# Layer-0 mixer: the gain-and-bias rebuild of the residual stream is moved later and split by token tile

A Trainium2 kernel in Tile, reviewed for correctness before it was run.

## The reference

~~~python
import math
import jax, jax.numpy as jnp
from jax import lax
import numpy as np
D_MODEL = 1024
BATCH = 1
SEQ = 256
DEPTH = 2
D_CONV = D_MODEL
D_HYENA = D_MODEL
N_BRANCHES = 2
CONV_WIDTH = 3
HYENA_ORDER = 2
N_DIRECTIONS = 2
POS_BANDS = 16
POS_EMB_DIM = 1 + 2 * POS_BANDS
FILTER_HIDDEN = 64
DECAY_TARGET = 1e-2
FAST_DECAY_PCT = 0.3
SLOW_DECAY_PCT = 1.5
PROJ_COLS = 3 * D_CONV + (HYENA_ORDER + 1) * D_HYENA + N_BRANCHES * D_MODEL
D_FF = 2816
N_EXPERTS = 8
TOP_K = 2
D_FF_EXPERT = 3584
N_DENSE = (DEPTH + 1) // 2
N_MOE = DEPTH // 2
DEEPNORM_ALPHA = (2 * DEPTH) ** 0.25
DEEPNORM_BETA = (8 * DEPTH) ** -0.25
LN_EPS = 1e-5
kernel_name = "hybrid_shortconv_hyena_moe_deepnorm_encoder"
def layer_norm(x, g, b):
    xf = x.astype(jnp.float32)
    mu = jnp.mean(xf, axis=-1, keepdims=True)
    var = jnp.mean(jnp.square(xf - mu), axis=-1, keepdims=True)
    return ((xf - mu) * lax.rsqrt(var + LN_EPS)).astype(x.dtype) * g + b
def dwconv3_centred(u, w):
    up = jnp.pad(u, ((0, 0), (1, 1), (0, 0)))
    return up[:, :-2] * w[0] + up[:, 1:-1] * w[1] + up[:, 2:] * w[2]
def hyena_pos_features(L):
    t = jnp.linspace(0.0, 1.0, L, dtype=jnp.float32)[:, None]
    bands = jnp.linspace(1e-4, POS_BANDS - 1, POS_BANDS, dtype=jnp.float32)[None, :]
    w = (2.0 * math.pi / L) * jnp.arange(L, dtype=jnp.float32)[:, None]
    ang = bands * w
    return jnp.concatenate([t, jnp.cos(ang), -jnp.sin(ang)], axis=-1), t
def decay_window(t):
    max_decay = math.log(DECAY_TARGET) / FAST_DECAY_PCT
    min_decay = math.log(DECAY_TARGET) / SLOW_DECAY_PCT
    deltas = jnp.linspace(min_decay, max_decay, D_HYENA, dtype=jnp.float32)
    return jnp.exp(-t * jnp.abs(deltas)[None, :])
def implicit_filters(L, w1, b1, freq, w2, b2, w3):
    f32 = jnp.float32
    z, t = hyena_pos_features(L)
    fr = freq.astype(f32)
    h = jnp.sin(fr * (z @ w1.astype(f32) + b1.astype(f32)))
    h = jnp.sin(fr * (h @ w2.astype(f32) + b2.astype(f32)))
    h = (h @ w3.astype(f32)).reshape(L, N_DIRECTIONS, D_HYENA)
    h = h * decay_window(t)[:, None, :]
    h = h * lax.rsqrt(jnp.sum(jnp.square(h), axis=0, keepdims=True) + 1e-6)
    return h[:, 0], h[:, 1]
def bidirectional_fft_conv(u, k_fwd, k_bwd):
    L = u.shape[1]
    n = 2 * L
    kern = jnp.concatenate([k_fwd, jnp.zeros_like(k_fwd[:1]), k_bwd[:0:-1]], axis=0)
    kf = jnp.fft.rfft(kern, n=n, axis=0)
    uf = jnp.fft.rfft(u.astype(jnp.float32), n=n, axis=1)
    y = jnp.fft.irfft(uf * kf[None], n=n, axis=1)[:, :L]
    return y.astype(u.dtype)
def hybrid_mixer(x, w_in, conv_a_w, conv_h_w, conv_h_b, flt_w1, flt_b1, flt_freq, flt_w2, flt_b2, flt_w3,
                 hyena_bias, w_a_out, w_h_out, w_o):
    proj = jnp.einsum('bsd,dp->bsp', x, w_in)
    a_b, a_c, a_u, h_in, gate_logits = jnp.split(
        proj, [D_CONV, 2 * D_CONV, 3 * D_CONV, 3 * D_CONV + (HYENA_ORDER + 1) * D_HYENA], axis=-1)
    y_a = a_b * dwconv3_centred(a_c * a_u, conv_a_w)
    h_in = dwconv3_centred(h_in, conv_h_w) + conv_h_b
    h_v, h_x1, h_x0 = jnp.split(h_in, HYENA_ORDER + 1, axis=-1)
    k_fwd, k_bwd = implicit_filters(x.shape[1], flt_w1, flt_b1, flt_freq, flt_w2, flt_b2, flt_w3)
    z = h_v * h_x1
    z = bidirectional_fft_conv(z, k_fwd, k_bwd) + z * hyena_bias
    y_h = h_x0 * z
    g_a, g_h = jnp.split(jax.nn.sigmoid(gate_logits), N_BRANCHES, axis=-1)
    merged = (g_a * jnp.einsum('bsc,cd->bsd', y_a, w_a_out)
              + g_h * jnp.einsum('bsc,cd->bsd', y_h, w_h_out))
    return jnp.einsum('bsd,de->bse', merged, w_o)
def swiglu(x, w1, w3, w2):
    return (jax.nn.silu(x @ w1) * (x @ w3)) @ w2
def moe_swiglu(x, router, w1, w3, w2):
    bsz, seq, d = x.shape
    xt = x.reshape(bsz * seq, d)
    logits = (xt @ router).astype(jnp.float32)
    top_vals, top_idx = lax.top_k(logits, TOP_K)
    top_w = jax.nn.softmax(top_vals, axis=-1)
    combine = jnp.einsum('tk,tke->te', top_w,
                         jax.nn.one_hot(top_idx, N_EXPERTS, dtype=jnp.float32)).astype(x.dtype)
    y = jnp.zeros_like(xt)
    for e in range(N_EXPERTS):
        y = y + combine[:, e:e + 1] * swiglu(xt, w1[e], w3[e], w2[e])
    return y.reshape(bsz, seq, d)
def setup_inputs(seed: int = 0) -> dict:
    key = jax.random.key(seed)
    ks = iter(jax.random.split(key, 32))
    def nrm(shape, scale):
        return jax.random.normal(next(ks), shape, jnp.float32) * scale
    D = D_MODEL
    return {
        "x": nrm((BATCH, SEQ, D), 1.0),
        "ln_in_g": 1.0 + nrm((D,), 0.01),
        "ln_in_b": nrm((D,), 0.01),
        "w_in": nrm((DEPTH, D, PROJ_COLS), D ** -0.5),
        "conv_a_w": nrm((DEPTH, CONV_WIDTH, D_CONV), CONV_WIDTH ** -0.5),
        "conv_h_w": nrm((DEPTH, CONV_WIDTH, (HYENA_ORDER + 1) * D_HYENA), CONV_WIDTH ** -0.5),
        "conv_h_b": nrm((DEPTH, (HYENA_ORDER + 1) * D_HYENA), 0.01),
        "flt_w1": nrm((DEPTH, POS_EMB_DIM, FILTER_HIDDEN), POS_EMB_DIM ** -0.5),
        "flt_b1": nrm((DEPTH, FILTER_HIDDEN), 0.01),
        "flt_freq": 1.0 + nrm((DEPTH, FILTER_HIDDEN), 0.01),
        "flt_w2": nrm((DEPTH, FILTER_HIDDEN, FILTER_HIDDEN), FILTER_HIDDEN ** -0.5),
        "flt_b2": nrm((DEPTH, FILTER_HIDDEN), 0.01),
        "flt_w3": nrm((DEPTH, FILTER_HIDDEN, N_DIRECTIONS * D_HYENA), FILTER_HIDDEN ** -0.5),
        "hyena_bias": nrm((DEPTH, D_HYENA), 1.0),
        "w_a_out": nrm((DEPTH, D_CONV, D), D_CONV ** -0.5),
        "w_h_out": nrm((DEPTH, D_HYENA, D), D_HYENA ** -0.5),
        "w_o": nrm((DEPTH, D, D), DEEPNORM_BETA * D ** -0.5),
        "ln_mix_g": 1.0 + nrm((DEPTH, D), 0.01),
        "ln_mix_b": nrm((DEPTH, D), 0.01),
        "ffn_w1": nrm((N_DENSE, D, D_FF), D ** -0.5),
        "ffn_w3": nrm((N_DENSE, D, D_FF), D ** -0.5),
        "ffn_w2": nrm((N_DENSE, D_FF, D), DEEPNORM_BETA * D_FF ** -0.5),
        "moe_router": nrm((N_MOE, D, N_EXPERTS), D ** -0.5),
        "moe_w1": nrm((N_MOE, N_EXPERTS, D, D_FF_EXPERT), D ** -0.5),
        "moe_w3": nrm((N_MOE, N_EXPERTS, D, D_FF_EXPERT), D ** -0.5),
        "moe_w2": nrm((N_MOE, N_EXPERTS, D_FF_EXPERT, D), DEEPNORM_BETA * D_FF_EXPERT ** -0.5),
        "ln_ffn_g": 1.0 + nrm((DEPTH, D), 0.01),
        "ln_ffn_b": nrm((DEPTH, D), 0.01),
    }
def reference(x, ln_in_g, ln_in_b, w_in, conv_a_w, conv_h_w, conv_h_b, flt_w1, flt_b1, flt_freq, flt_w2, flt_b2,
              flt_w3, hyena_bias, w_a_out, w_h_out, w_o, ln_mix_g, ln_mix_b, ffn_w1, ffn_w3, ffn_w2, moe_router,
              moe_w1, moe_w3, moe_w2, ln_ffn_g, ln_ffn_b):
    h = layer_norm(x, ln_in_g, ln_in_b)
    for l in range(DEPTH):
        mix = hybrid_mixer(h, w_in[l], conv_a_w[l], conv_h_w[l], conv_h_b[l], flt_w1[l], flt_b1[l], flt_freq[l],
                           flt_w2[l], flt_b2[l], flt_w3[l], hyena_bias[l], w_a_out[l], w_h_out[l], w_o[l])
        h = layer_norm(DEEPNORM_ALPHA * h + mix, ln_mix_g[l], ln_mix_b[l])
        j = l // 2
        if l % 2 == 0:
            f = swiglu(h, ffn_w1[j], ffn_w3[j], ffn_w2[j])
        else:
            f = moe_swiglu(h, moe_router[j], moe_w1[j], moe_w3[j], moe_w2[j])
        h = layer_norm(DEEPNORM_ALPHA * h + f, ln_ffn_g[l], ln_ffn_b[l])
    return h
_drawn_inputs = setup_inputs
def setup_inputs(seed=0):
    import zlib
    import numpy as np
    out = dict(_drawn_inputs(seed))
    spreads = {}
    factors = {'ln_in_g': 3.069,
     'ln_in_b': 3.227,
     'conv_h_b': 4.553,
     'flt_b1': 5.908,
     'flt_freq': 8.0,
     'flt_b2': 4.606,
     'ln_mix_g': 3.035,
     'ln_mix_b': 2.723,
     'ln_ffn_g': 3.389,
     'ln_ffn_b': 3.378}
    for name, (base, spread) in spreads.items():
        noise = np.random.default_rng([zlib.crc32(name.encode()), seed]).standard_normal(out[name].shape)
        drawn = base * np.exp(spread * noise) if base else spread * noise
        out[name] = __import__('jax').numpy.asarray(drawn.astype(out[name].dtype))
    for name, factor in factors.items():
        out[name] = (out[name] * factor).astype(out[name].dtype)
    return out
~~~

## The kernel before

This version passed the check below.

Parts that the change does not touch are left out, as marked.

~~~python
import math
from contextlib import ExitStack
import numpy as np
import concourse.bass as bass
import concourse.tile as tile
from concourse import mybir
from concourse.bass import ds
F32 = mybir.dt.float32
F32R = mybir.dt.float32r
BF16 = mybir.dt.bfloat16
I32 = mybir.dt.int32
U32 = mybir.dt.uint32
AF = mybir.ActivationFunctionType
ALU = mybir.AluOpType
P = 128
S = 256
D = 1024
KT = D // P
DEPTH = 2
N_LN = 1 + 2 * DEPTH
NF = 22
NE = 8
NG = 7
NX = 2
NB = 7
NH = 6
HALF = 1024
CAP = 96
LEAN = {"ranks": (0, 1, 5, 2, 6, 3, 4, 7), "wide": (1, 2, 3, 4), "units": ((0,), (1, 2), (3, 4), (5,), (6, 7))}
FULL = {"ranks": (0, 6, 1, 2, 7, 3, 4, 5), "wide": (0, 1, 2, 3, 4, 5), "units": ((0,), (1, 2), (3, 4), (5,), (6,), (7,))}
ALPHA = (2 * DEPTH) ** 0.25
LN_EPS = 1e-5
MAGIC = 12582912.0
TWO_PI = 2.0 * math.pi
# ... lines 35 to 38 left out
PI_F = float(np.nextafter(np.float32(math.pi), np.float32(0)))
V_LN = 0
V_CAW = V_LN + N_LN * 2 * KT
V_CHW = V_CAW + DEPTH * 3 * 8
V_CHB = V_CHW + DEPTH * 3 * 24
V_BIAS = V_CHB + DEPTH * 24
V_RT = V_BIAS + DEPTH * 8
V_N = V_RT + KT * NE
A_ORDER = [(j, w) for j in range(4) for w in range(3)]
class Weights:
    def __init__(self, tc, nc, wt_pool, hl_pool, nbuf, ahead):
# ... lines 50 to 53 left out
        self.tc, self.after = tc, ()
        self.ins = []
        self.halved = ()
        self.whole = None
        self.free = [(lambda: wt_pool.tile([P, 2048], F32, name="wt"), True)] * nbuf
# ... lines 59 to 70 left out
    def chunk(self, n):
        return self.src[n]() if callable(self.src[n]) else self.src[n]
    def load(self, upto=None):
        while self.free and self.nd < len(self.src) and (upto is None or self.nd < upto):
            a = self.free.pop(0)
            t = a[0]()
            if self.whole is not None and self.nd >= self.whole:
                a = (lambda t=t: t), a[1]
            if self.nd in self.halved:
                for h in range(2):
                    c = slice(h * HALF, (h + 1) * HALF)
                    self.nc.sync.dma_start(t[:, c], self.chunk(self.nd)[:, c])
            else:
                self.nc.sync.dma_start(t, self.chunk(self.nd))
            self.raw[self.nd] = t, a
            self.nd += 1
    def split(self, upto):
        ins = ()
        while self.ns < min(upto, 2 * (len(self.src) if self.whole is None else self.whole)):
            n, half = divmod(self.ns, 2)
            self.load(n + 1)
            raw, a = self.raw[n]
            hl = self.hlp.tile([P, 2, HALF], F32R, name="hl", tag="hl")
            hi, lo = hl[:, 0], hl[:, 1]
            with ExitStack() as st:
                for i in self.after:
                    st.enter_context(self.tc.issue_after(i))
                ins = hilo(self.nc, hi, lo, raw[:, half * HALF:(half + 1) * HALF])
            self.ins.append(ins)
            self.parts[self.ns] = hi, lo
            self.after = ()
            self.ns += 1
            if half:
# ... lines 104 to 106 left out
                self.load()
        return ins
    def behind(self, back=0):
        st = ExitStack()
        for i in self.ins[-1 - back]:
            st.enter_context(self.tc.issue_after(i))
        return st
    def next(self, mixed=False):
        n = self.nu
        self.nu += 1
        def cols(o, w):
            h, o = 2 * n + o // HALF, o % HALF
            self.split((2 * n if mixed else h) + 1 + self.ahead)
            self.parts.pop(2 * n - 1, None)
            if not mixed:
                self.parts.pop(h - 1, None)
            return tuple(p[:, o:o + w] for p in self.parts[h])
        return cols
# ... lines 125 to 135 left out
def hilo(nc, hi, lo, src):
    a = nc.scalar.activation(hi, src, AF.Copy)
    v = nc.vector.tensor_tensor(out=lo, in0=src, in1=hi.bitcast(F32), op=ALU.subtract)
    return a.ins, v.ins
def mm3(nc, out, lhs, rhs, start, stop):
    (ah, al), (bh, bl) = lhs, rhs
    nc.tensor.matmul(out, ah, bh, start=start, stop=False)
    nc.tensor.matmul(out, ah, bl, start=False, stop=False)
    nc.tensor.matmul(out, al, bh, start=False, stop=stop)
def down_order(last):
    if last:
        return [(k, tt, hf) for tt in range(2) for hf in range(2) for k in range(2)]
    return [(k, tt, hf) for k in range(2) for tt in range(2) for hf in range(2)]
def groups(g):
    return [q for q in (2 * g, 2 * g + 1) if q < NG]
NS = (NG + 1) // 2
# ... lines 152 to 166 left out
def body(tc, nc, x, vec, rows, fg, winT, zT, fw1, fw2, fb, fw3, w_in, w_ao, w_ho, w_o, w13, w2,
# ... lines 168 to 170 left out
    consts = ctx.enter_context(tc.tile_pool(name="consts", bufs=1))
    hp = ctx.enter_context(tc.tile_pool(name="hp", bufs=1))
    small = ctx.enter_context(tc.tile_pool(name="small", bufs=4))
    psum = ctx.enter_context(tc.tile_pool(name="psum", bufs=1, space=bass.MemoryType.PSUM))
    def mm_bank(shape=(P, 2, 256)):
        t = psum.tile(list(shape), F32, name="mm", tag="mm", bufs=3)
        return t
    def acc_bank(shape=(P, 512)):
        t = psum.tile(list(shape), F32, name="acc", tag="acc", bufs=4)
        return t
    def tp_bank(shape=(P, 4, P)):
        t = psum.tile(list(shape), F32, name="tp", tag="tp", bufs=1)
        return t
    def warm(n, after=None):
# ... lines 185 to 187 left out
        with ExitStack() as st:
            if after is not None:
                st.enter_context(tc.issue_after(after.ins))
            for _ in range(n):
                nc.tensor.matmul(t, ones_b, ones_b[:, None, :].to_broadcast([P, 4, P]), start=True, stop=True)
    dctx = ExitStack()
    wts = dctx.enter_context(tc.tile_pool(name="wts", bufs=3, side="right"))
    hls = dctx.enter_context(tc.tile_pool(name="hls", bufs=NH, side="right"))
    big = ctx.enter_context(tc.tile_pool(name="big", bufs=NB))
    mix = ExitStack()
    xp = mix.enter_context(tc.tile_pool(name="xp", bufs=1))
    tmp = mix.enter_context(tc.tile_pool(name="tmp", bufs=10))
    def big8(shape, dt=F32):
        t = big.tile(list(shape), dt, name="big", tag="big")
        return t
    def t2k(shape=(P, 2, 256), dt=F32):
        t = tmp.tile(list(shape), dt, name="t2k", tag="t2k")
# ... lines 205 to 210 left out
    vec_s = consts.tile([P, V_N], F32)
    id_s = consts.tile([P, P], F32)
    nc.sync.dma_start(id_s, cst[0])
    cst_s = consts.tile([P, 3, P], F32)
    tri_s, ones_s, iota_s = (cst_s[:, q] for q in range(3))
    zT_s = xp.tile([33, S], F32)
    fw1_s = xp.tile([33, DEPTH, 64], F32)
    fw2_s = xp.tile([64, DEPTH, P], F32)
    fb_s = xp.tile([P, DEPTH, 3], F32)
    tri_b = consts.tile([P, P], BF16)
    ones_b = consts.tile([P, P], BF16)
    mhalf = consts.tile([P, 2], F32)
# ... lines 223 to 230 left out
    W = Weights(tc, nc, wts, hls, 3, NH - 1)
    for l in range(DEPTH):
# ... lines 233 to 247 left out
        if l == 0:
            for f in range(NF):
                W.add(w13[f])
                if f >= 2 and f % 2 == 0:
                    W.add(w2[f // 2 - 1])
            W.add(w2[NF // 2 - 1])
# ... lines 254 to 269 left out
    ff = xp.tile([P, 2, 4, P], F32R)
    gg = xp.tile([P, 4, 2, P], F32R)
    fl = xp.tile([P, S], F32R)
# ... lines 273 to 275 left out
    def sin_of(ps, l):
# ... lines 277 to 283 left out
        for c in (C1, C2, C3):
            nc.vector.scalar_tensor_tensor(out=a, in0=q, scalar=-c, in1=a, op0=ALU.mult, op1=ALU.add)
        last["sin"] = nc.vector.tensor_scalar(out=a, in0=a, scalar1=-PI_F, scalar2=PI_F, op0=ALU.max, op1=ALU.min)
        last["sina"] = nc.scalar.activation(b, a, AF.Sin)
    kern = {}
    def flt_bank(l, shape=(P, 2, 256)):
        return acc_bank(shape) if l == 0 else mm_bank(shape)
    def flt_h(l, which):
        n = 64 * (1 + which)
        if which == 0:
            flt_load(l, 0)
            flt_load(l, 1)
            lhs, rhs = fw1_s[:, l], zT_s
        else:
            lhs, rhs = fw2_s[:, l], fs.pop((l, "h"))
        ps = flt_bank(l, [n, S])
        nc.tensor.matmul(ps, lhs, rhs, start=True, stop=True)
        t = xp.tile([n, S], F32, name="fh", tag="fh")
# ... lines 302 to 304 left out
        else:
            fs[l] = xp.tile([P, S], F32R, name="fr", tag="fr"), fl
            nc.scalar.activation(fs[l][0], t, AF.Copy)
            nc.vector.tensor_tensor(out=fl[:64], in0=t[:64], in1=fs[l][0][:64].bitcast(F32), op=ALU.subtract)
    def flt_load(l, ct):
        if ct < 8:
            wn = tmp.tile([P, S], F32, name="wn", tag="wn", bufs=3)
            nc.sync.dma_start(wn, winT[ct])
            w3 = tmp.tile([P, 2, P], F32, name="w3", tag="w3", bufs=2)
            nc.sync.dma_start(w3, fw3[l, ct])
            fs[l, "w", ct] = wn, w3
    def flt_w(l, ct):
        if (l, "w", ct) in fs:
            wn, w3 = fs.pop((l, "w", ct))
            wr = tmp.tile([P, 2, P], F32R, name="wr", tag="wr", bufs=2)
            with tc.issue_after(last["sina"].ins):
                nc.scalar.activation(wr, w3, AF.Copy)
            nc.vector.tensor_tensor(out=wr[64:], in0=w3[64:], in1=wr[64:].bitcast(F32), op=ALU.subtract)
            fs[l, "p", ct] = wn, wr
            flt_load(l, ct + 2)
    def flt_c(l, ct):
        flt_w(l, ct)
        wn, wr = fs.pop((l, "p", ct))
        ps = flt_bank(l)
        for s in range(2):
# ... lines 330 to 335 left out
        ss = small.tile([P, 2], F32, name="ss", tag="ss")
# ... lines 337 to 339 left out
        rn = small.tile([P, 2], F32, name="rn", tag="rn")
# ... lines 341 to 348 left out
    def flt_t(l, ct):
# ... lines 350 to 352 left out
        kq = fs[l, "k", q]
        sd = fs.pop((l, "sd", ct))
        tb = acc_bank([P, 2, 2, P]) if l == 0 else tp_bank([P, 2, 2, P])
        for s in range(2):
            for pt in range(2):
# ... lines 358 to 360 left out
    def flt_d(l, q, later=None):
# ... lines 362 to 364 left out
        kk = kern[l, half]
        kq = fs.pop((l, "k", q))
        c = slice((q % 2) * 256, (q % 2 + 1) * 256)
        for re in range(2):
# ... lines 369 to 372 left out
            if later is None:
                a, b = t2k([P, 256]), ps[:, 1]
                nc.scalar.activation(a, ps[:, 0], AF.Copy)
            else:
                t = t2k()
                nc.scalar.activation(t, ps, AF.Copy)
# ... lines 379 to 382 left out
            if later is None:
                combine()
            else:
                later.append(combine)
    fs = {}
    steps = []
    def fill():
        if steps:
            for f, *a in steps.pop(0):
                f(*a)
    h_t = hp.tile([P, 2, D], F32, name="h_t", tag="h_t")
    last = {}
    def stats(t, tt):
        st = small.tile([P, 2, 6], F32, name="st", tag="st")
        for hf in range(2):
            nc.vector.bn_stats(out=st[:, hf], in_=t[:, tt, hf * 512:(hf + 1) * 512])
        mv = small.tile([P, 2], F32, name="mv", tag="mv")
        nc.vector.bn_aggr(out=mv, in_=st)
        rs = small.tile([P, 1], F32, name="rs", tag="rs")
        nc.vector.tensor_scalar(out=rs, in0=mv[:, 1:2], scalar1=LN_EPS, scalar2=None, op0=ALU.add)
        last["pow"] = nc.gpsimd.tensor_tensor(out=rs, in0=rs, in1=mhalf[:, 0:1], op=ALU.pow)
        return mv, rs
    def norm(t, tt):
        mv, rs = stats(t, tt)
        for hf in range(2):
            c = slice(hf * 512, (hf + 1) * 512)
            last["norm"] = nc.vector.tensor_scalar(out=t[:, tt, c], in0=t[:, tt, c], scalar1=mv[:, 0:1], scalar2=rs,
                                                   op0=ALU.subtract, op1=ALU.mult)
    gb = {}
    def load_gb(i):
        t = big8([P, 2, D])
        src = rows[i]
        with tc.issue_after(last["pow"].ins):
            nc.gpsimd.dma_start(t, bass.AP(tensor=src.tensor, offset=src.offset, ap=[[0, P], [D, 2], [1, D]]))
        gb[i] = t
    def h_from_n(i, n, behind):
        g = gb.pop(i)
        with tc.issue_after(behind):
            go = nc.vector.memset(h_t[:, :, 0:1], 0.0)
        with tc.issue_after(go.ins):
            for tt in range(2):
                nc.gpsimd.tensor_tensor(out=h_t[:, tt], in0=n[:, tt], in1=g[:, 0], op=ALU.mult)
                nc.gpsimd.tensor_tensor(out=h_t[:, tt], in0=h_t[:, tt], in1=g[:, 1], op=ALU.add)
    def to_T(i, n, want_parts=True):
        xf = big8([P, KT, S])
        xh = xl = None
        if want_parts:
            xh = hp.tile([P, KT, S], F32R, name="xh", tag="xh")
            xl = hp.tile([P, KT, S], F32R, name="xl", tag="xl")
        tbs = [acc_bank([P, 2, 2, P]) for _ in range(4)]
        for tt in range(2):
            for kp in range(4):
                for k in range(2):
                    kk = 2 * kp + k
                    ins = nc.tensor.transpose(tbs[kp][:, k, tt], n[:, tt, kk * P:(kk + 1) * P], id_s)
            warm((8, 10 if want_parts else 2)[tt], ins)
        for kp in range(4):
            tb = tbs[kp]
            k0 = 2 * kp
            for k in range(2):
                kk = k0 + k
                g, b = ln_g(i)[:, kk:kk + 1], ln_b(i)[:, kk:kk + 1]
                if kp % 2:
                    ev = nc.vector.tensor_scalar(out=xf[:, kk], in0=tb[:, k], scalar1=g, scalar2=b, op0=ALU.mult,
                                                 op1=ALU.add)
                else:
                    ea = nc.scalar.activation(xf[:, kk], tb[:, k], AF.Identity, bias=b, scale=g)
            if want_parts:
                W.after = hilo(nc, xh[:, k0:k0 + 2], xl[:, k0:k0 + 2], xf[:, k0:k0 + 2])
                last["xl"] = W.after[1]
        if not want_parts:
            W.after = ea.ins, ev.ins
        return xf, xh, xl
    def residual(banks):
        r = big8([P, 2, D])
        for tt in range(2):
            for hf in range(2):
                c = slice(hf * 512, (hf + 1) * 512)
                nc.vector.scalar_tensor_tensor(out=r[:, tt, c], in0=h_t[:, tt, c], scalar=ALPHA,
                                               in1=banks[tt][hf], op0=ALU.mult, op1=ALU.add)
            norm(r, tt)
# ... lines 464 to 471 left out
    def conv_taps(o, src, wbase, pt):
        last["conv"] = nc.vector.scalar_tensor_tensor(out=o[:, pt, 1:], in0=src[:, pt, :S - 1], scalar=vcol(wbase, 3 * pt),
                                       in1=o[:, pt, 1:], op0=ALU.mult, op1=ALU.add)
        nc.vector.scalar_tensor_tensor(out=o[:, pt, :S - 1], in0=src[:, pt, 1:], scalar=vcol(wbase, 3 * pt + 2),
# ... lines 476 to 482 left out
    def g_parts(a):
        gh = xp.tile([P, 256], F32R, name="gh", tag="gh", bufs=4)
        gl = xp.tile([P, 256], F32R, name="gl", tag="gl", bufs=4)
        hilo(nc, gh, gl, a)
        return gh, gl
    def mixer(l, xh, xl, n):
        xs = (lambda k: xh[:, k], lambda k: xl[:, k])
        def fill0():
            if l == 0:
                fill()
        z = big8([P, KT, S])
        zp = {}
        def z_parts(j):
            tb = tp_bank([P, 2, 2, P])
            for tt in range(2):
                for c in range(2):
                    nc.tensor.transpose(tb[:, tt, c], z[:, 2 * j + c, tt::2], id_s)
            src = tb.rearrange("p t c q -> p t (c q)")
            half = j // 2
            if j % 2 == 0:
                zp[half] = big8([P, 2, 2, 512], F32R)
            cs = slice((j % 2) * 256, (j % 2 + 1) * 256)
            hilo(nc, zp[half][:, 0, :, cs], zp[half][:, 1, :, cs], src)
        for j in range(4):
            ps = proj(W.next(), xs)
            if l == 0 and j == 2:
                with W.behind():
                    hilo(nc, ff[:, 0], ff[:, 1], fg_raw[:, 0])
                    hilo(nc, gg[:, :, 0], gg[:, :, 1], fg_raw[:, 1])
            v = t2k()
            conv_h(ps, v, l, 2 * j)
            fill0()
            ps = proj(W.next(), xs)
            x1 = t2k()
            conv_h(ps, x1, l, 8 + 2 * j)
            nc.gpsimd.tensor_tensor(out=z[:, 2 * j:2 * j + 2], in0=v, in1=x1, op=ALU.mult)
            if j:
                z_parts(j - 1)
            if j == 2 - l:
                h_from_n(2 * l, n, last["conv"].ins)
            fill0()
        x0 = big8([P, KT, S])
        def x0_chunk(j):
            ps = proj(W.next(), xs)
            conv_h(ps, x0[:, 2 * j:2 * j + 2], l, 16 + 2 * j)
        sp = {}
        def dft_a(half):
            zz = zp[half]
            u = []
            for q in range(4):
                a = acc_bank()
                mm3(nc, a, (ff[:, 0, q], ff[:, 1, q]), (zz[:, 0, q // 2], zz[:, 1, q // 2]), True, True)
                u.append(a)
            sums, diffs = [], []
            for re in range(2):
                a = t2k([P, 512])
                b = t2k([P, 512])
                nc.scalar.activation(a, u[re], AF.Copy)
                nc.vector.tensor_tensor(out=b, in0=u[2 + re], in1=a, op=ALU.add)
                nc.vector.tensor_tensor(out=a, in0=a, in1=u[2 + re], op=ALU.subtract)
                sums.append(b)
                diffs.append(a)
            sp[half] = [sums, diffs]
        def dft_b(half, q):
            kk = kern[l, half]
            xr, xi = sp[half][q]
            a = t2k([P, 512])
            b = t2k([P, 512])
            nc.vector.tensor_tensor(out=a, in0=xr, in1=kk[:, 0, q], op=ALU.mult)
# ... lines 552 to 569 left out
        def idft(half):
            yh, yl = sp.pop(half)
            o = big8([P, 2, 4, S], F32R)
            for cp in range(2):
# ... lines 574 to 581 left out
                        nc.tensor.matmul(ps[:, r, 0], yl[:, q + 1, cs], gg[:, q + 1, 0], start=False, stop=False)
                        nc.tensor.matmul(ps[:, r], yh[:, q + 1, cs], gg[:, q + 1], start=False, stop=True)
                    ct = half * 4 + 2 * cp + c
                    v = t[:, c].rearrange("p m r -> p r m")
                    nc.vector.scalar_tensor_tensor(out=v, in0=z[:, ct].rearrange("p (m r) -> p r m", r=2),
                                                   scalar=vcol(V_BIAS, l * 8 + ct), in1=ps[:, :, 0],
                                                   op0=ALU.mult, op1=ALU.add)
                    nc.vector.tensor_tensor(out=v, in0=ps[:, :, 1], in1=v, op=ALU.add)
                ct = half * 4 + 2 * cp
                t = t.rearrange("p c m r -> p c (m r)")
                nc.gpsimd.tensor_tensor(out=t, in0=t, in1=x0[:, ct:ct + 2], op=ALU.mult)
                hilo(nc, o[:, 0, 2 * cp:2 * cp + 2], o[:, 1, 2 * cp:2 * cp + 2], t)
            yhalf[half] = o
        yah = {}
        def a_chunk(j, which, st):
            ps = proj(W.next(), xs)
            wb = V_CAW + l * 24 + 2 * j * 3
            if which == 0:
                st["c"] = t2k()
                nc.scalar.activation(st["c"], ps, AF.Copy)
            elif which == 1:
                c = st["c"]
                nc.vector.tensor_tensor(out=c, in0=ps, in1=c, op=ALU.mult)
                o = t2k()
                st["o"] = o
                for pt in range(2):
                    nc.scalar.activation(o[:, pt], c[:, pt], AF.Copy, scale=vcol(wb, 3 * pt + 1))
                    conv_taps(o, c, wb, pt)
            else:
                o = st["o"]
                nc.vector.tensor_tensor(out=o, in0=ps, in1=o, op=ALU.mult)
                if j % 2 == 0:
                    yah[j // 2] = big8([P, 2, 4, S], F32R)
                q = 2 * (j % 2)
                hilo(nc, yah[j // 2][:, 0, q:q + 2], yah[j // 2][:, 1, q:q + 2], o)
        sts = [{} for _ in range(4)]
        chunks = [(x0_chunk, j) for j in range(4)] + [(a_chunk, j, w, sts[j]) for j, w in A_ORDER]
        o = 4 if l == 0 else 1
        after = {1: [(z_parts, 3)]}
        for q, ev in enumerate(([(dft_a, 0)], [(dft_b, 0, 0)], [(dft_b, 0, 1)], [(dft_a, 1), (dft_c, 0)], [(dft_b, 1, 0)],
                                [(dft_b, 1, 1), (idft, 0)], [], [(dft_c, 1)], [], [], [], [(idft, 1)])):
            after[o + q] = after.get(o + q, []) + ev
        for q, (f, *a) in enumerate(chunks):
            f(*a)
            fill0()
            for g, *b in after.get(q, ()):
                g(*b)
        yas = (lambda k: yah[k // 4][:, 0, k % 4], lambda k: yah[k // 4][:, 1, k % 4])
        yhs = (lambda k: yhalf[k // 4][:, 0, k % 4], lambda k: yhalf[k // 4][:, 1, k % 4])
        acc = [[acc_bank() for _ in range(2)] for _ in range(2)]
        def wo(j, m):
            w = W.next(j == 3)
            for k, tt, hf in down_order(j == 3):
                ts = slice(tt * P, (tt + 1) * P)
                mm3(nc, acc[tt][hf], (m[k][0][:, ts], m[k][1][:, ts]),
                    w(k * D + hf * 512, 512), j == 0 and k == 0, j == 3 and k == 1)
        prev = None
        if l == 0:
            with W.behind():
                nc.scalar.activation(tri_b, tri_s, AF.Copy)
            steps.extend([[(flt_h, 1, 0)], [], [(flt_h, 1, 1)], [], [(flt_c, 1, 0)], [(flt_c, 1, 1)]]
                         + [[(flt_t, 1, c - 2), (flt_c, 1, c)] for c in (2, 3)] + [[(flt_t, 1, 2)], [(flt_t, 1, 3), (flt_w, 1, 5)]])
        for j in range(4):
            ps = proj(W.next(), xs)
            ga = t2k()
            nc.scalar.activation(ga, ps, AF.Sigmoid)
            fill0()
            ps = proj(W.next(), yas)
            nc.vector.tensor_tensor(out=ga, in0=ps, in1=ga, op=ALU.mult)
            fill0()
            ps = proj(W.next(), xs)
            gh = t2k()
            nc.scalar.activation(gh, ps, AF.Sigmoid)
            fill0()
            ps = proj(W.next(), yhs)
            nc.vector.tensor_tensor(out=gh, in0=ps, in1=gh, op=ALU.mult)
            nc.vector.tensor_tensor(out=ga, in0=ga, in1=gh, op=ALU.add)
            if l == 1 and j == 1:
                W.extend(lambda: big8([P, 2048]), 3)
            if prev is not None:
# ... lines 662 to 665 left out
    def ffn(xh, xl, n):
        acc = [[acc_bank() for _ in range(2)] for _ in range(2)]
        g = {}
        def up(f):
# ... lines 670 to 675 left out
            nc.scalar.activation(a, ps[:, 0], AF.Silu)
            last["gate"] = nc.vector.tensor_tensor(out=a, in0=ps[:, 1], in1=a, op=ALU.mult)
            g[f] = g_parts(a)
        def down(i):
            w = W.next(i == NF // 2 - 1)
            gs = g.pop(2 * i), g.pop(2 * i + 1)
            for k, tt, hf in down_order(i == NF // 2 - 1):
                ts = slice(tt * P, (tt + 1) * P)
                mm3(nc, acc[tt][hf], (gs[k][0][:, ts], gs[k][1][:, ts]),
                    w(k * D + hf * 512, 512), i == 0 and k == 0, i == NF // 2 - 1 and k == 1)
        for f in range(NF):
            up(f)
            if f == 2:
                h_from_n(1, n, last["gate"].ins)
            if NF - 9 <= f:
                fill()
            if f >= 2 and f % 2 == 0:
                down(f // 2 - 1)
        down(NF // 2 - 1)
# ... lines 695 to 699 left out
    for tt in range(2):
        norm(n_t, tt)
    W.after = (last["norm"].ins,)
    W.split(1)
    xf, xh, xl = to_T(0, n_t)
    W.split(2)
    with W.behind():
        flt_h(0, 0)
    W.after = (last["sin"].ins,)
    steps.extend([[], [], [(flt_h, 0, 1)], [(flt_c, 0, 0)], [(flt_c, 0, 1)]])
    for c in range(2, 8):
        steps.append([(flt_t, 0, c - 2), (flt_c, 0, c)] + ([(flt_d, 0, c // 2 - 2)] if c in (4, 6) else []))
    steps.extend([[(flt_t, 0, 6), (flt_d, 0, 2)], [(flt_t, 0, 7)], [(flt_d, 0, 3)]])
    load_gb(0)
    dump("xf0", xf)
    li = 0
    for l in range(DEPTH):
        acc = mixer(l, xh, xl, n_t)
        li += 1
        if l == 1:
            mix.close()
            wts2 = dctx.enter_context(tc.tile_pool(name="wts2", bufs=NX, side="right"))
            W.extend(lambda: wts2.tile([P, 2048], F32, name="wt"), NX)
            W.parts.clear()
            W.extend(lambda: hls.tile([P, 2048], F32, name="wt", tag="hl"), NH)
            W.extend(lambda: big8([P, 2048]), NB - 5)
        else:
            load_gb(li)
        n_t = residual(acc)
# ... lines 729 to 756 left out
    def rt(shape, name, dt=F32):
        t = hp.tile(list(shape), dt, name=name, tag=name)
# ... lines 759 to 770 left out
    hx = hp.tile([P, 2, D], F32, name="xh", tag="xh")
# ... lines 772 to 782 left out
    def logits(hf):
        for k in (4 * hf, 4 * hf + 2, 4 * hf + 1, 4 * hf + 3):
            ins = nc.tensor.matmul(lge, vec_s[:, V_RT + k * NE:V_RT + (k + 1) * NE], xf[:, k], start=k == 0,
                                   stop=k == KT - 1)
        return ins
    with tc.issue_after(logits(0).ins):
        back = [turn_back(tt, 0) for tt in range(2)]
    with ExitStack() as st:
        for q in W.after:
            st.enter_context(tc.issue_after(q))
        for tt in range(2):
            h_half(tt, 0, back[tt])
    ins = logits(1)
    lgs = consts.tile([NE, S], F32, name="lgs", tag="lgs")
    cp = nc.scalar.activation(lgs, lge, AF.Copy)
    lgp = tp_bank([P, 2, NE])
    with tc.issue_after(ins.ins):
        back = [turn_back(0, 1)]
        for tt in range(2):
            ins = nc.tensor.transpose(lgp[:, tt], lgs[:, tt * P:(tt + 1) * P], id_s[:NE, :NE])
    with tc.issue_after(ins.ins):
        back.append(turn_back(1, 1))
    warm(8, ins)
    nc.vector.tensor_copy(lg, lgp)
    for tt in range(2):
# ... lines 808 to 823 left out
    def moe_pools(stack):
        return {"mo": stack.enter_context(tc.tile_pool(name="mo", bufs=1))}
    def one_hot(pools, cols):
        g = pools["mo"].tile([P, 2, sum(n for _, n in cols)], F32, name="oneh", tag="oneh")
        o = 0
        for col, n in cols:
            for tt in range(2):
                last["oneh"] = nc.vector.tensor_scalar(out=g[:, tt, o:o + n], in0=iota_s[:, :n], scalar1=col(tt), scalar2=None,
                                                       op0=ALU.is_equal)
            o += n
        return g
    def gather(xe, g, half):
        n = g.shape[-1]
        for c in range(2):
# ... lines 838 to 842 left out
            if c:
                last["xv"] = nc.vector.tensor_copy(xe[:, k:k + 2], ps)
            else:
                last["xa"] = nc.scalar.activation(xe[:, k:k + 2], ps, AF.Copy)
    def new_xe(pools, g):
        return pools["mo"].tile([P, KT, g.shape[-1]], F32, name="xe", tag="xe", bufs=2)
    def slots_T(pools, g):
# ... lines 850 to 853 left out
        t = pools["mo"].tile([P, 2, P], F32R, name="gt", tag="gt", bufs=2)
# ... lines 855 to 858 left out
    def moe_run(pools, W, items, get_x, get_gt, comb_col, hook, wide=lambda e: True):
# ... lines 860 to 863 left out
        def up_proj(e, xe, g):
# ... lines 865 to 867 left out
            for kh in range(2):
                ch = [[whole(W) for _ in gs] for _ in range(2)]
                def cols(w, b, q4):
                    t, o = (ch[w][b][0], 0) if len(gs) == 2 else (ch[w][0][0], b * n)
                    return t[:, q4 * 512 + o:q4 * 512 + o + n]
                for q4 in range(4):
                    k = 4 * kh + q4
                    for r in range(len(banks)):
                        for q in range(4):
                            w, b, sg = (r, q // 2, q % 2) if r < 2 else (q // 2, q % 2, 2)
                            nc.tensor.matmul(banks[r][32 * q:32 * q + 32, :n], xe[:, k, 32 * sg:32 * sg + 32], cols(w, b, q4),
                                             start=k == 0, stop=k == KT - 1, tile_position=(0, 32 * q))
# ... lines 880 to 883 left out
        def gate(banks, n):
            a = mo.tile([P, 512], F32, name="act", tag="act", bufs=2)
# ... lines 886 to 889 left out
            b = mo.tile([P, 512], F32, name="act2", tag="act2", bufs=2)
# ... lines 891 to 893 left out
        def turn(a, n):
            a, b = a
            m = n // P
            at = mo.tile([P, 4, P], F32, name="at", tag="at", bufs=2)
# ... lines 898 to 903 left out
            bt = mo.tile([P, 4, 64], F32, name="bt", tag="bt", bufs=2)
# ... lines 905 to 909 left out
        def down_proj(e, g, ats, m, between=None):
            at, bt = ats
            if g == 0:
                ybank[e] = acc_bank(), acc_bank() if wide(e) else None
            ya, yb = ybank[e]
            f = 0
            for c in range(len(groups(g))):
                ch = [whole(W) for _ in range(2)]
                for h in range(2):
                    first, stops = g == 0 and f == 0, g == NS - 1 and f == m - 1
                    for b in range(2):
                        for q in range(4):
                            db, sg = q // 2, q % 2
                            nc.tensor.matmul(ya[32 * q:32 * q + 32], at[:, f, 64 * b + 32 * sg:64 * b + 32 * sg + 32],
                                             ch[b][0][:, h * D + db * 512:h * D + (db + 1) * 512], start=first and b == 0,
                                             stop=stops and b == 1, tile_position=(0, 32 * q))
                    for q in range(4 if wide(e) else 0):
                        db, b = q // 2, q % 2
                        nc.tensor.matmul(yb[32 * q:32 * q + 32], bt[:, f, 32 * b:32 * b + 32],
# ... lines 929 to 931 left out
                for _, done in ch:
                    done()
                if c == 0 and between is not None:
                    between()
            if g == NS - 1:
                ya, yb = ybank.pop(e)
                rows = P if wide(e) else 64
                y = mo.tile([P, 2, 512], F32, name="y", tag="y")
                for db in range(2):
# ... lines 941 to 944 left out
                yp = hp.tile([P, 2, 2, 512], F32R, name="xl", tag="xl")
# ... lines 946 to 948 left out
        def scatter():
            while ydone:
                e, rows, yh, yl = ydone.pop()
                gt = get_gt(e)
                for tt in range(2):
                    for hf in range(2):
# ... lines 955 to 957 left out
                        nc.tensor.matmul(ps, gt[:rows, tt], yl[:, hf], start=False, stop=True)
                        nc.vector.scalar_tensor_tensor(out=h_t[:, tt, c], in0=ps, scalar=comb_col(tt, e),
                                                       in1=h_t[:, tt, c], op0=ALU.mult, op1=ALU.add)
        for e, g in items:
            ends = (e, g) == items[-1]
# ... lines 963 to 965 left out
            if pend is not None:
                down_proj(*pend, (lambda: at.append(turn(a, n))) if ends else None)
            if not at:
                at.append(turn(a, n))
# ... lines 970 to 976 left out
    first = {"mo": mctx.enter_context(tc.tile_pool(name="mo0", bufs=1))}
    def mt(shape, name, dt=F32, pool=first):
        return pool["mo"].tile(list(shape), dt, name=name, tag=name)
    g0 = one_hot(first, [(lambda tt: posm[:, tt, 0:1], CAP)])
    with tc.issue_after(last["oneh"].ins), tc.issue_after(cp.ins):
        for tt in range(2):
            ins = h_half(tt, 1, back[tt])
    x0 = big8([P, KT, S])[:, :, :CAP]
    gbf = big8([P, 2, D])
# ... lines 986 to 1012 left out
    def experts(plan, W, pools):
# ... lines 1014 to 1019 left out
        def slots(e):
            return CAP if wide(e) else 64
        def unit_of(e):
            return next(u for u in units if e in u)
# ... lines 1024 to 1028 left out
        def hook(e, g):
            if e == 0 and g == 1:
                for tt in range(2):
                    nc.gpsimd.tensor_scalar(out=h_t[:, tt], in0=hx[:, tt], scalar1=ALPHA, scalar2=None, op0=ALU.mult)
            if e == NE - 2 and g == 0:
                src = rows[N_LN - 1]
                nc.gpsimd.dma_start(gbf, bass.AP(tensor=src.tensor, offset=src.offset, ap=[[0, P], [D, 2], [1, D]]))
            if g == 1:
                gts[e] = slots_T(pools, oneh.pop(e))
            if e == NE - 1 or g not in (1, 2) or unit_of(e) == unit_of(e + 1):
                return
            u = unit_of(e + 1)
            if g == 1:
                hot[u] = one_hot(pools, [(lambda tt, r=ranks[q]: posm_r[:, tt, r:r + 1], slots(q)) for q in u])
            else:
                x = new_xe(pools, hot[u])
                for half in range(2):
                    gather(x, hot[u], half)
                hand_out(u, hot.pop(u), x)
        hand_out(units[0], g0, x0)
        nc.vector.tensor_tensor(out=ew[:, :, 1], in0=v8[:, :, 1], in1=v8[:, :, 0], op=ALU.subtract)
# ... lines 1050 to 1060 left out
        for src, dst in ((posm, posm_r), (comb, comb_r)):
            for tt in range(2):
                nc.vector.tensor_tensor(out=pick, in0=perm, in1=src[:, tt, None, :].to_broadcast([P, NE, NE]), op=ALU.mult)
                nc.vector.reduce_sum(out=dst[:, tt], in_=pick, axis=mybir.AxisListType.X)
        moe_run(pools, W, m_items, lambda e: xes[e], lambda e: gts.pop(e),
                lambda tt, e: comb_r[:, tt, ranks[e]:ranks[e] + 1], hook, wide)
    def over(pools, bufs, cap, begin):
        with ExitStack() as octx:
            opos = octx.enter_context(tc.tile_pool(name="opos", bufs=1))
            cols = [opos.tile([P, 2, NE], F32, name=f"rot{q}") for q in range(2)]
# ... lines 1071 to 1074 left out
            with tc.For_i(0, NE, 1) as ei:
                OW = Weights(tc, nc, None, None, 0, 0)
# ... lines 1077 to 1087 left out
                for t in cols:
                    r = opos.tile([P, 2, NE], F32, name="rot", tag="rot")
# ... lines 1090 to 1117 left out
_ARGS = ["x", "vec", "rows", "fg", "winT", "zT", "fw1", "fw2", "fb", "fw3", "w_in", "w_ao", "w_ho", "w_o",
         "w13", "w2", "m13", "m2", "cst"]
def _constants():
# ... lines 1121 to 1137 left out
    return {"zT": z.T.copy(), "winT": win.T.reshape(8, P, S).copy(), "fg": fg.astype(f32),
            "cst": np.stack([np.eye(P), np.triu(np.ones((P, P)), 1), np.ones((P, P)),
                             np.tile(np.arange(P), (P, 1))]).astype(f32)}
# ... lines 1141 to 1172 left out
def kernel(**inputs):
# ... lines 1174 to 1178 left out
    for name in _ARGS:
        v = lay[name]
        arrays[f"in_{name}_dram"] = v
        args[name] = nc.dram_tensor(f"in_{name}_dram", v.shape, mybir.dt.from_np(v.dtype),
                                    kind="ExternalInput").ap()
    args["out"] = nc.dram_tensor("out_0_dram", (2, P, D), F32, kind="ExternalOutput").ap()
# ... lines 1185 to 1189 left out
~~~

## The change

The layer-0 call that rebuilds `h_t` from the normalised input on GpSimd leaves the z-projection loop, where GpSimd also does the z products. It now runs in two halves, one per token tile, after chunks 3 and 7 of the x0/a projection sequence. Each half is anchored behind a Vector instruction of that chunk region, so the long GpSimd multiplies spread over a quieter stretch. Layer 1 and the FFN keep the single full call through the default `tts=(0, 1)`.

~~~diff
--- before.py
+++ after.py
@@ -414,14 +414,14 @@
         src = rows[i]
         with tc.issue_after(last["pow"].ins):
             nc.gpsimd.dma_start(t, bass.AP(tensor=src.tensor, offset=src.offset, ap=[[0, P], [D, 2], [1, D]]))
         gb[i] = t
-    def h_from_n(i, n, behind):
-        g = gb.pop(i)
+    def h_from_n(i, n, behind, tts=(0, 1)):
+        g = gb.pop(i) if 1 in tts else gb[i]
         with tc.issue_after(behind):
-            go = nc.vector.memset(h_t[:, :, 0:1], 0.0)
+            go = nc.vector.memset(h_t[:, tts[0]:tts[-1] + 1, 0:1], 0.0)
         with tc.issue_after(go.ins):
-            for tt in range(2):
+            for tt in tts:
                 nc.gpsimd.tensor_tensor(out=h_t[:, tt], in0=n[:, tt], in1=g[:, 0], op=ALU.mult)
                 nc.gpsimd.tensor_tensor(out=h_t[:, tt], in0=h_t[:, tt], in1=g[:, 1], op=ALU.add)
     def to_T(i, n, want_parts=True):
         xf = big8([P, KT, S])
@@ -517,9 +517,9 @@
             conv_h(ps, x1, l, 8 + 2 * j)
             nc.gpsimd.tensor_tensor(out=z[:, 2 * j:2 * j + 2], in0=v, in1=x1, op=ALU.mult)
             if j:
                 z_parts(j - 1)
-            if j == 2 - l:
+            if l == 1 and j == 1:
                 h_from_n(2 * l, n, last["conv"].ins)
             fill0()
         x0 = big8([P, KT, S])
         def x0_chunk(j):
@@ -608,9 +608,9 @@
                     nc.scalar.activation(o[:, pt], c[:, pt], AF.Copy, scale=vcol(wb, 3 * pt + 1))
                     conv_taps(o, c, wb, pt)
             else:
                 o = st["o"]
-                nc.vector.tensor_tensor(out=o, in0=ps, in1=o, op=ALU.mult)
+                last["ac"] = nc.vector.tensor_tensor(out=o, in0=ps, in1=o, op=ALU.mult)
                 if j % 2 == 0:
                     yah[j // 2] = big8([P, 2, 4, S], F32R)
                 q = 2 * (j % 2)
                 hilo(nc, yah[j // 2][:, 0, q:q + 2], yah[j // 2][:, 1, q:q + 2], o)
@@ -625,8 +625,10 @@
             f(*a)
             fill0()
             for g, *b in after.get(q, ()):
                 g(*b)
+            if l == 0 and q in (3, 7):
+                h_from_n(0, n, last["conv" if q == 3 else "ac"].ins, (q // 4,))
         yas = (lambda k: yah[k // 4][:, 0, k % 4], lambda k: yah[k // 4][:, 1, k % 4])
         yhs = (lambda k: yhalf[k // 4][:, 0, k % 4], lambda k: yhalf[k // 4][:, 1, k % 4])
         acc = [[acc_bank() for _ in range(2)] for _ in range(2)]
         def wo(j, m):
~~~

## The check

The check is the build for the chip, then a run in the instruction-level simulator with its race detector on. The run must end, and the outputs must be finite and agree with the reference within bounds. The ways it can end:

A. it passes
B. a data race: two accesses to the same memory (SBUF, PSUM or DRAM) that nothing orders, a PSUM bank conflict among them
C. a semaphore race: a wait that different increments can meet, or an increment or clear that is not ordered with a wait and can change what the wait sees
D. deadlock or hang: instructions wait on each other for ever, whether the build finds the cycle, the simulator stops, or the run times out
E. NaN or inf turns up in an output or on the way
F. wrong values: finite, but they differ from the reference by more than the check allows
G. a read of memory that was never written or still holds another tile's data, or an access out of bounds
H. the build refuses the kernel: no space, an operand or instruction that the hardware rules do not allow, or a check of the builder such as low-precision accumulation
I. the chip stops the program with an error

## The review, before the run

**Values, indices, ordering.** `h_from_n(0, n, ..., (q // 4,))` gives tile 0 at q=3 and tile 1 at q=7. `gb[i]` is read first and popped only when `1 in tts`. The memset slice `tts[0]:tts[-1] + 1` covers exactly the tiles that are then overwritten in full. `h_t` is next read in `residual`, after both halves. `last["conv"]` is set by `x0_chunk(3)`, and `last["ac"]` by chunk 6, which is `(0, 2)`. Both are Vector instructions traced before the memset. Tile tracks every access to `n`, `g` and `h_t`, so no race or unwritten read appears. The arithmetic is unchanged.

**Lifetimes in `big` (least trusted).** `n` and `gb[0]` each hold one of `NB = 7` slots of tag `big`. They used to be released at j=2, just before the sixth `fill0` step. Now both stay until the tile-1 half at q=7.

Some allocations are in omitted lines. The kernel parts `kq` (hi/lo, two signals, two parities, 256 channels) and `kern[l, half]` (indexed `kk[:, 0, q]`, 512 wide) come to 8 KiB each. The visible pools are:
- `wts` 24, `hls` 48 and `big` 56 KiB
- `xp` about 21.5 and `tmp` 27 KiB
- `hp`, `consts` and `small` about 31 KiB

That is about 207 KiB. The Trainium skill's SBUF page gives about 208 KiB usable, so `kq` and `kern` almost certainly live in `big`.

**Old count.** Eight fills happen in the j loop, so chunk 0 runs `flt_t 3`, chunk 1 `flt_t 4` and `flt_d 1`, chunk 3 `flt_t 6` and `flt_d 2`. At chunk 3, z, zp0, zp1, kern0, x0 and kq2 are live, and kq3 makes seven. kern1 takes kq2's slot once `flt_d 2`'s matmuls are done. That fits seven exactly.

**New count, in first-write order.**
- n, gb, z, zp0, kq0, zp1, kq1: seven.
- kern0 takes kq0's slot after `flt_d 0`.
- x0 can wait for `flt_d 1` to free kq1.
- Now n, gb, z, zp0, zp1, kern0, x0 fill all seven, and kq2 needs an eighth.

Who can release a slot for kq2?
- zp0 needs `dft_a(0)`, at q=4. Its `acc` banks come after `flt_d 2`'s `acc` banks in code order, and the matmuls that first write those read kq2.
- zp1 needs `dft_a(1)`, and kern0 needs `dft_b(0, 1)`. Both come later still.
- z and x0 last until `idft(1)`.
- n and gb need the tile-1 half, behind `last["ac"]` in chunk 6. That multiply uses the `t2k` tiles of chunks 4 and 5. The `t2k` tile `a` in `flt_d 2` comes earlier in that tag, and it is copied from the blocked matmul result.

Each path returns to kq2, so Tile's reordering cannot open the cycle. It can slide ready work past a blocked write, but it keeps first writes within a tag in order.

**If only `kern` were in `big`.** kern1 is then the eighth tile. `flt_d 2` holds two of the four `acc` banks, which leaves two for `dft_a(0)`. Chunk 5's `o` follows `dft_a`'s `t2k` tiles, but `dft_a(0)` can run in those two banks and free zp0 for kern1, so this does not close. The change survives if `kern` is stored elsewhere. Then the peak at `dft_c(0)` is n, gb, z, x0, yah0 plus two spectrum tiles, which is seven.

**Other resources.** `mm` and `tp` use is unchanged. The `acc` order is unchanged. GpSimd reads SBUF only. The `issue_after` anchors are same-engine edges pointing backwards in code order, so they make no cycle alone. Layer 1 still calls at j=1, and the FFN is untouched. No dtype or operand form is new, so the builder has nothing else to refuse.

**Chances.** A 18%, B 1%, C 1%, D 75%, E 1%, F 1%, G 1%, H 2%, I 0%.

Forecast: D

## The result

The version deadlocked.

~~~text
DeadlockException: Deadlock detected!
Tile w3_2805 (needed by I-2806, InstDMACopy from kernel.py::314) is waiting for a slot of tag 'w3' (without tag= or offset=, a tile's tag is its name) of pool 'tmp' (bufs=2); all of that tag's slots are held by w3_2464, w3_2468.
Tile big_1161 (needed by I-1167, InstActivation from kernel.py::137) is waiting for a slot of tag 'big' (without tag= or offset=, a tile's tag is its name) of pool 'big' (bufs=7); all of that tag's slots are held by big_1005, big_249, big_251, big_542, big_82, big_945, big_982.
Tile wn_2815 (needed by I-2816, InstDMACopy from kernel.py::312) is waiting for a slot of tag 'wn' (without tag= or offset=, a tile's tag is its name) of pool 'tmp' (bufs=3); all of that tag's slots are held by wn_2462, wn_2466, wn_2803.
Tile mm_1662 (needed by I-1668, InstMatmult from kernel.py::142) is waiting for a slot of tag 'mm' (without tag= or offset=, a tile's tag is its name) of pool 'psum' (bufs=3); all of that tag's slots are held by mm_1406, mm_1498, mm_1593.
Tile hl_1692 (needed by I-1693, InstActivation from kernel.py::137) is waiting for a slot of tag 'hl' (without tag= or offset=, a tile's tag is its name) of pool 'hls' (bufs=6); all of that tag's slots are held by hl_1436, hl_1499, hl_1528, hl_1594, hl_1623, hl_1663.
Tile wt_1770 (needed by I-1771, InstDMACopy from kernel.py::84) is waiting for a slot of tag 'wt' (without tag= or offset=, a tile's tag is its name) of pool 'wts' (bufs=3); all of that tag's slots are held by wt_1502, wt_1597, wt_1666.
If the tiles on a line above must be live at the same time, raise bufs= for their tag or give some of them another tag.
  line 1187, in kernel: with tile.TileContext(nc) as tc:
~~~

## The repair

A later version passed the same check. Against the failing version:

~~~diff
--- before.py
+++ after.py
@@ -620,20 +620,20 @@
         after = {1: [(z_parts, 3)]}
         for q, ev in enumerate(([(dft_a, 0)], [(dft_b, 0, 0)], [(dft_b, 0, 1)], [(dft_a, 1), (dft_c, 0)], [(dft_b, 1, 0)],
                                 [(dft_b, 1, 1), (idft, 0)], [], [(dft_c, 1)], [], [], [], [(idft, 1)])):
             after[o + q] = after.get(o + q, []) + ev
         for q, (f, *a) in enumerate(chunks):
             f(*a)
             fill0()
             for g, *b in after.get(q, ()):
                 g(*b)
-            if l == 0 and q in (3, 7):
-                h_from_n(0, n, last["conv" if q == 3 else "ac"].ins, (q // 4,))
+            if l == 0 and q == 3:
+                h_from_n(0, n, last["conv"].ins)
         yas = (lambda k: yah[k // 4][:, 0, k % 4], lambda k: yah[k // 4][:, 1, k % 4])
         yhs = (lambda k: yhalf[k // 4][:, 0, k % 4], lambda k: yhalf[k // 4][:, 1, k % 4])
         acc = [[acc_bank() for _ in range(2)] for _ in range(2)]
         def wo(j, m):
             w = W.next(j == 3)
             for k, tt, hf in down_order(j == 3):
                 ts = slice(tt * P, (tt + 1) * P)
                 mm3(nc, acc[tt][hf], (m[k][0][:, ts], m[k][1][:, ts]),
                     w(k * D + hf * 512, 512), j == 0 and k == 0, j == 3 and k == 1)
~~~

## Why

**The fault.** Pool `big` has seven slots. The change keeps `n` and `gb[0]` in two of them until the tile-1 call of `h_from_n`. That call is anchored on an instruction which cannot run until another `big` tile has a slot.

**Naming the waiter.** Tiles and instructions share one counter (`w3_2805`, then `I-2806`). `big_1161` is needed by `I-1167`, the activation in `hilo`. In `flt_t` a new `kq`, its `acc` bank `tb` and four transposes take 1161 to 1166, so the first `hilo` activation is 1167. `z_parts`, `idft` and `a_chunk` do not fit that gap of six. By order this is `kq2`, from `flt_t(0, 4)` in chunk 1.

**Naming the holders.** `big_249` and `big_251` fit `load_gb(0)` (tile 249, DMA 250) followed by `z`. `big_982` and `big_1005` are 23 apart, which fits `kern0`, the 22 numbers of `flt_d(0, 0)`, then `x0`. By allocation order `big_82`, `big_542` and `big_945` are `n`, `zp0` and `zp1`. Together these are seven live tiles.

**Code order.** All seven holders come before `kq2`. After `kq2` come:
- `flt_d(0, 2)` in chunk 3
- chunk 4, with `dft_a(0)`
- chunk 5, which writes `o`
- chunk 6, which sets `last["ac"]`
- the tile-1 half after chunk 7

**Why no slot is freed.** `kq2` waits for any holder to finish.
- `zp0` is freed by `dft_a(0)`, whose `acc` banks follow those of `flt_d(0, 2)`. The matmuls there read `kq2`.
- `zp1`, `kern0`, `z` and `x0` are released later along the same path.
- `n` and `gb` wait for the tile-1 half, which waits for chunk 6's `last["ac"]`. Its operand `o` and chunk 4's `c` are `t2k` tiles. In that tag they stand behind the `t2k` of `flt_d(0, 2)`, which cannot be written without `kq2`.

The tile-0 half frees nothing, because `n` and `gb` are whole tiles that tile 1 still reads.

**The PSUM line agrees.** One `proj` takes 57 numbers: 48 matmuls, the bank, two `hl` tiles with two instructions each, and one `wt` with its DMA. Chunk 4 adds 2 for its copy, 7 for `flt_t(0, 7)` and 26 for `dft_a(0)`, giving 92, the gap from `mm_1406` to `mm_1498`. So the held banks are chunks 4, 5 and 6, and `mm_1662` is chunk 7 waiting. The `hl`, `wt`, `w3` and `wn` lines read as knock-on waits.

**The repair.** `if l == 0 and q == 3:` with `h_from_n(0, n, last["conv"].ins)` does both tiles at once. That anchor is a tap of `x0_chunk(3)`, which needs weights, `xh`/`xl`, an `mm` bank and `x0`, but not `kq2`. The call still stands after `kq2` in the code. Tile can run it while `kq2` waits, and it frees two slots, for `kq2` and `kq3`. This is a cure, since the release no longer depends on the waiter. The leftover `last["ac"]`, the `tts` parameter and the sliced memset play no part.

**Not settled.** The lines that allocate `kq` and `kern` are left out, as are the transposes and `hilo` call of `flt_t`, so these placements rest on the numbering. Keeping the split with an anchor that does not depend on `kq2` was not run, nor was an eighth slot.

## On a chip

The fault never reaches a chip: the exception comes from line 1187, `with tile.TileContext(nc) as tc:`, while slots are being assigned, so no schedule exists to run. This rests on the tool message; nothing shown describes a chip behaviour for it.

## The review in hindsight

The review was right, and for the cause the message bears out. The deciding step was to list the live tiles in first-write order, "Now n, gb, z, zp0, zp1, kern0, x0 fill all seven, and kq2 needs an eighth", and then to ask of every holder what releases it. Those seven agree with the held list as far as the numbering can show.

It also did not stop at the release coming later in the code. It followed `last["ac"]` back through the `t2k` order to `flt_d 2`. That is what separates the failing version from the repair, whose release also stands after `kq2` in the code.

The real weakness was the placement of `kq` and `kern`. The review inferred it from a sum of about 207 KiB, part of which rests on left-out lines. It marked that as the place of least trust and kept 18% for it.

## What to carry to other kernels

When a last reader is moved later, list the tiles of its pool tag that are live between the old and new places, and count them against `bufs`. If the count is one too many, ask whether the moved reader, including its `issue_after` anchor, can run without the tile that now waits. Follow the first-write order of every tag on that path, not only data dependences. Splitting a read by halves does not release the tile until the last half is done.
